# A change to a kernel

A Trainium2 kernel in raw Bass. Each change is traced through the code before it is run; then its result is given, and at the end why.

## The inputs

From the reference program:

~~~python
D_MODEL = 1024
BATCH = 1
SEQ = 2048
DEPTH = 1
CHUNK = 64
Q_BLOCK = 128
MLA_HEADS = 8
MLA_NOPE = 64
MLA_ROPE = 32
MLA_V = 64
MLA_Q_RANK = 256
MLA_KV_RANK = 128
ROPE_THETA = 10000.0
D_MLA = MLA_HEADS * MLA_V
HG_HEADS = 4
HG_DK = 128
HG_DV = 128
D_HG = HG_HEADS * HG_DV
D_MIX = D_MLA + D_HG
IN_SIZES = (MLA_Q_RANK, MLA_KV_RANK, MLA_ROPE, HG_HEADS * HG_DK, HG_HEADS * HG_DV, HG_HEADS * HG_DK, HG_HEADS * HG_DV)
IN_COLS = sum(IN_SIZES)
N_GROUPS = 4
EXPERTS_PER_GROUP = 8
N_EXPERTS = N_GROUPS * EXPERTS_PER_GROUP
TOP_K = 2
D_EXPERT = 512
MOE_BLOCK = 128
RMS_EPS = 1e-6
LN_EPS = 1e-5
ALPHA = (2.0 * DEPTH) ** 0.25
BETA = (8.0 * DEPTH) ** -0.25
kernel_name = "hybrid_mla_hgrn2_hiermoe_deepnorm"
~~~

The reference program's inputs, by name, type and shape:

~~~text
x: float32 [1, 2048, 1024]
positions: int32 [1, 2048]
w_in: float32 [1, 1024, 2464]
q_norm_g: float32 [1, 256]
w_uq: float32 [1, 256, 768]
kv_norm_g: float32 [1, 128]
w_ukv: float32 [1, 128, 1024]
mla_out_g: float32 [1, 512]
hg_lb_logits: float32 [2, 512]
hg_norm_g: float32 [1, 128]
w_out: float32 [1, 1024, 1024]
ln1_g: float32 [1, 1024]
ln1_b: float32 [1, 1024]
w_router_group: float32 [1, 1024, 4]
b_router_group: float32 [1, 4]
w_router_expert: float32 [1, 1024, 32]
b_router_expert: float32 [1, 32]
w1: float32 [1, 32, 1024, 512]
w3: float32 [1, 32, 1024, 512]
w2: float32 [1, 32, 512, 1024]
ln2_g: float32 [1, 1024]
ln2_b: float32 [1, 1024]
~~~

## The kernel

This version passes the check below. Parts that the changes do not touch are left out, as marked.

~~~python
from contextlib import ExitStack
import numpy as np
import concourse.bass as bass
from concourse import mybir
F32 = mybir.dt.float32
I32 = mybir.dt.int32
U32 = mybir.dt.uint32
F32R = mybir.dt.float32r
ALU = mybir.AluOpType
ACT = mybir.ActivationFunctionType
AX = mybir.AxisListType.X
P = 128
SEQ, DM = 2048, 1024
KT = DM // P
# ... lines 15 to 18 left out
NG, EPG = 4, 8
NE = NG * EPG
DE = 512
NT = SEQ // P
# ... lines 23 to 50 left out
CHOOSE, PLACE = 21, 16
# ... lines 52 to 57 left out
        self.op, self.cell, self.sem = op, cell, sem
# ... lines 59 to 65 left out
def since(eng, sem, count):
    if not isinstance(count, int) or count > 0:
        eng.wait_ge(sem, count)
# ... lines 69 to 122 left out
def phase_a(nc, t, d):
    with ExitStack() as ctx:
        sb = lambda name, shape, dt=F32: ctx.enter_context(nc.sbuf_tensor(name, shape, dt))
        sems = []
        def sem(name):
            sems.append(nc.alloc_semaphore(name))
            return sems[-1]
        psum = lambda name: ctx.enter_context(nc.psum_tensor(name, [P, 512], F32))
# ... lines 131 to 160 left out
        PAIR = ((B[0], B[1]), (U[0], U[1]))
# ... lines 162 to 188 left out
        with nc.Block() as block:
# ... lines 190 to 237 left out
            def _(pe):
                def project(out, w, cols, x, k):
                    pe.matmul(out, wh[w][:, k, cols], xh[x][:, k, :], start=(k == 0), stop=False)
                    pe.matmul(out, wh[w][:, k, cols], xl[x][:, k, :], start=False, stop=False)
                    return pe.matmul(out, wl[w][:, k, cols], xh[x][:, k, :], start=False, stop=(k == KT - 1))
# ... lines 243 to 385 left out
            def _(act):
# ... lines 387 to 465 left out
                def raws(j):
                    first, second = PAIR[j % 2]
# ... lines 468 to 501 left out
            def _(v):
# ... lines 503 to 523 left out
                def step(ins):
                    bounds[0] += 1
                    ins.then_inc(bound, 1)
                    v.wait_ge(bound, bounds[0])
# ... lines 528 to 546 left out
                def span(m, last):
# ... lines 548 to 585 left out
                    v.tensor_tensor(bc, bc, mid, ALU.subtract).then_inc(centred, 1)
# ... lines 587 to 729 left out
    half = next(x for x in range(2) if (n, i) in SCORES[k][x])
    before = SCORES[k][half][:SCORES[k][half].index((n, i))]
# ... lines 732 to 735 left out
        for half in range(2):
# ... lines 737 to 743 left out
def phase_b(nc, t, d):
    with ExitStack() as ctx:
        sb = lambda name, shape, dt=F32: ctx.enter_context(nc.sbuf_tensor(name, shape, dt))
        t["spent"] = []
        def sem(name):
            t["spent"].append(nc.alloc_semaphore(name))
            return t["spent"][-1]
        psum = lambda name, n=512: ctx.enter_context(nc.psum_tensor(name, [P, n], F32))
# ... lines 752 to 767 left out
        S = [psum(f"pS{i}") for i in range(4)]
# ... lines 769 to 774 left out
        exp_done = sem("exp_done"); turned = sem("turned"); t_hi = sem("t_hi"); t_lo = sem("t_lo"); weighed = sem("weighed")
# ... lines 776 to 791 left out
        with nc.Block() as block:
# ... lines 793 to 817 left out
            def _(pe):
# ... lines 819 to 841 left out
                def project(p):
                    kind, h, c = p
                    x, g = h % 2, h // 2 % 2
                    at = slice(c * 512, (c + 1) * 512)
                    if c == 0 and x == 0 and kind == "k":
                        pe.wait_ge(w_loaded[g], h // 4 * 48 + 48)
                    b = free_bank(S_AT["prep", p])
                    if c == 3 and h < 2:
                        pe.wait_ge(late, 5)
                    if kind == "k":
                        ins = pe.matmul(b[:], wk[:, g], t["ckvn"][:, at], start=True, stop=True)
                    elif kind == "q":
                        for k in range(2):
                            ins = pe.matmul(b[:], wq[:, g, k, x, :], t["cqn"][:, k, at], start=(k == 0), stop=(k == 1))
                    else:
                        for i in range(4):
                            ins = pe.matmul(b[:, i * P:(i + 1) * P], t["ckvn"][:, (4 * c + i) * P:(4 * c + i + 1) * P],
                                            wv[:, g], start=True, stop=True)
                    ins.then_inc(prep, 1)
# ... lines 861 to 876 left out
                def turn(u):
# ... lines 878 to 885 left out
                    ins.then_inc(turned, 1)
# ... lines 887 to 905 left out
                def fold(n):
                    pe.wait_ge(o_copied, n + 1)
                    for i in range(2):
                        ins = pe.matmul(O[n % 2][:, 2 * P + i * VD:2 * P + (i + 1) * VD], oT[:, n % 2, i * P:(i + 1) * P], t["stack"][:],
                                        start=True, stop=True)
                    ins.then_inc(o_folded, 1)
# ... lines 912 to 927 left out
            def _(act):
                for c in range(4):
                    act.wait_ge(folded, c + 1)
                    for x in range(2):
                        half = slice(64 - 64 * x, 128 - 64 * x)
                        nc.scalar.copy(kh[half, x, c * 512:(c + 1) * 512], S[c][half, :]).then_inc(rope_copied, 1)
                def copy(p):
                    kind, h, c = p
                    m, at = PREP_NO[p], slice(c * 512, (c + 1) * 512)
                    b = S[S_AT["prep", p] % 4]
                    act.wait_ge(prep, m + 1)
                    if kind == "q":
                        half, no = slice(h % 2 * 64, h % 2 * 64 + 64), chunk_no(p)
                        if no >= 2:
                            act.wait_ge(q_lo, no - 1)
                        nc.scalar.copy(qst[half, no % 2], b[half, :]).then_inc(q_copied, 1)
                    elif kind == "k":
                        for x in range(2):
                            half = slice(x * 64, x * 64 + 64)
                            nc.scalar.copy(kh[half, key_slot(h + x), at], b[half, :]).then_inc(k_copied, 1)
                    else:
                        for x in range(2):
                            nc.scalar.copy(vs[:, (h + x) % 3, 4 * c:4 * c + 4, 0:VD],
                                           b[:].rearrange("p (i x c) -> p x i c", i=4, x=2)[:, x]).then_inc(v_hi, 1)
                def round_q(p):
# ... lines 953 to 955 left out
                    nc.scalar.copy(qh[:, no % QRING], qst[:, no % 2]).then_inc(q_hi, 1)
                def exp(n, i, j):
                    w, tile = width(n, i, j), 2 * n + i
                    if j == 0:
                        act.wait_ge(nmx_ready, tile + 1)
                        k = GROUP_OF[n]
                        if k >= 2:
                            act.wait_ge(turned, UNIT_AT[GROUPS[k - 1][0]])
# ... lines 964 to 967 left out
                def cast(u):
                    act.wait_ge(turned, u + 1)
# ... lines 970 to 972 left out
                    nc.scalar.copy(ph[:, u % RING, 0:w], T[u % NTB][:, 0:w]).then_inc(t_hi, 1)
                def copy_o(n):
# ... lines 975 to 977 left out
                    nc.scalar.copy(oT[:, n % 2], O[n % 2][:, 0:2 * P]).then_inc(o_copied, 1)
# ... lines 979 to 1002 left out
            def _(pool):
                for no in range(NQC):
                    pool.wait_ge(q_hi, no + 1)
                    nc.gpsimd.tensor_tensor(ql[:, no % QRING], qst[:, no % 2], qh[:, no % QRING].bitcast(F32), ALU.subtract).then_inc(q_lo, 1)
# ... lines 1007 to 1012 left out
            def _(v):
# ... lines 1014 to 1016 left out
                def rope_rest(c):
                    for x in range(2):
                        half, at = slice(64 - 64 * x, 128 - 64 * x), slice(c * 512, (c + 1) * 512)
                        v.wait_ge(rope_copied, 2 * c + 1 + x)
                        v.tensor_tensor(kl[half, x, at], S[c][half, :], kh[half, x, at].bitcast(F32), ALU.subtract).then_inc(rope_lo, 1)
# ... lines 1022 to 1039 left out
                def split_k(p):
                    kind, h, c = p
                    at, b = slice(c * 512, (c + 1) * 512), S[S_AT["prep", p] % 4]
                    for x in range(2):
                        half = slice(x * 64, x * 64 + 64)
                        v.wait_ge(k_copied, K_AT[PREP_NO[p]] + 1 + x)
                        v.tensor_tensor(kl[half, key_slot(h + x), at], b[half, :], kh[half, key_slot(h + x), at].bitcast(F32),
                                        ALU.subtract).then_inc(k_lo, 1)
                def split_v(p):
# ... lines 1049 to 1051 left out
                    for x in range(2):
                        rows = vs[:, (h + x) % 3, 4 * c:4 * c + 4]
                        v.tensor_tensor(rows[:, :, VD:2 * VD], b[:].rearrange("p (i x c) -> p x i c", i=4, x=2)[:, x],
                                        rows[:, :, 0:VD].bitcast(F32), ALU.subtract).then_inc(v_lo, 1)
# ... lines 1056 to 1075 left out
                def rest(u):
                    w = len(pair_halves(*UNITS[u])) * P
                    v.wait_ge(t_hi, u + 1)
                    v.tensor_tensor(pl[:, u % RING, 0:w], T[u % NTB][:, 0:w], ph[:, u % RING, 0:w].bitcast(F32),
                                    ALU.subtract).then_inc(t_lo, 1)
                def invert(n):
                    both = slice(2 * n, 2 * n + 2)
                    v.wait_ge(exp_done, EXP_AT[n][1] + PIECES[n][1])
                    v.tensor_reduce(rin[:, both], rsum[:, both], AX, ALU.add).then_inc(rs_ready, 1)
                    v.wait_ge(rs_ready, n + 1)
                    v.reciprocal(rin[:, both], rin[:, both]).then_inc(rin_ready, 1)
                def divide(n):
                    both = slice(2 * n, 2 * n + 2)
# ... lines 1089 to 1092 left out
                    v.tensor_tensor(a[:, n % 4], O[n % 2][:, 2 * P:2 * P + 2 * VD].rearrange("p (i c) -> p i c", i=2),
                                    rin[:, both].unsqueeze(2).broadcast_to([P, 2, VD]), ALU.mult).then_inc(a_ready, 1)
# ... lines 1095 to 1109 left out
def choose(v, go, t, s, pair, w):
    logits = t["lg"][:, pair, :]
# ... lines 1112 to 1130 left out
    go(v.tensor_tensor(s["both"][:], t["oh"][:, 0, pair, :], t["oh"][:, 1, pair, :], ALU.add))
    go(v.tensor_tensor(t["de"][:, pair], s["m2"][:], s["m1"][:], ALU.subtract))
def ranked(v, go, t, s, ranks, w):
    for i in range(w):
        go(v.tensor_tensor(s["rk"][:, i], ranks[:, 0, i], t["carry"][:], ALU.add))
        go(v.tensor_tensor(t["carry"][:], ranks[:, 1, i], t["carry"][:], ALU.add))
def spots(v, go, t, s, pair, w):
    four = lambda a: a.unsqueeze(3).broadcast_to([P, 2, w, P])
    go(v.tensor_tensor(s["pr"][:], t["oh"][:, :, pair, :], s["rk"][:].unsqueeze(1).broadcast_to([P, 2, w, NE]), ALU.mult))
# ... lines 1140 to 1146 left out
    go(v.tensor_copy(t["q"][:, :, pair], s["qq"][:]))
    go(v.tensor_tensor(t["at_row"][:, :, pair, :], t["rows"][:, R_BLOCK:R_BLOCK + P].unsqueeze(1).unsqueeze(1).broadcast_to([P, 2, w, P]),
                       four(s["sl"][:]), ALU.is_equal))
    go(v.tensor_tensor(t["at_tok"][:, :, pair, :], t["at_row"][:, :, pair, :].bitcast(F32),
                       t["token"][:, pair].unsqueeze(1).unsqueeze(3).broadcast_to([P, 2, w, P]), ALU.mult))
def route_scratch(sb, w):
    return {n: sb(f"r{w}_{n}", [P] + shape) for n, shape in (
        ("gmax", [w]), ("geq", [w, NG]), ("ix", [w]), ("eq", [w, NE]), ("e1", [w, NE]), ("e2", [w, NE]), ("m1", [w]), ("m2", [w]), ("both", [w, NE]),
        ("rk", [w, NE]), ("pr", [2, w, NE]), ("sl", [2, w]), ("qq", [2, w]), ("ranks", [2, w, NE]))}
class Chain:
    def __init__(self, eng, sem, base):
        self.eng, self.sem, self.base, self.n = eng, sem, base, 0
# ... lines 1159 to 1162 left out
def phase_c(nc, t, d):
    with ExitStack() as ctx:
        sb = lambda name, shape, dt=F32: ctx.enter_context(nc.sbuf_tensor(name, shape, dt))
        sem = lambda name: ctx.enter_context(nc.semaphore(name))
        psum = lambda name, n=512: ctx.enter_context(nc.psum_tensor(name, [P, n], F32))
        wr, rb, ga = (t[n] for n in ("wr", "rb", "ga"))
        g1 = sb("g1", [P, DM]); b1 = sb("b1", [P, DM])
        c_loaded = sem("c_loaded")
# ... lines 1171 to 1178 left out
        ah = sb("anT_hi", [P, 2, 4, P], F32R); al = sb("anT_lo", [P, 2, 4, P], F32R)
        hp = sb("hp", [P, 2, DM])
        st = sb("st", [P, 2, 2, 6])
# ... lines 1182 to 1188 stand in the diff
        L = psum("cL")
        r_loaded = sem("r_loaded"); x_loaded = sem("xc_loaded")
# ... lines 1191 to 1197 stand in the diff
        hd = d["h"].rearrange("(s i p) n -> s i p n", p=P, i=2)
        STEPS = NT // 2
        held = sem("hold_c")
        rs = route_scratch(sb, 2)
        r_consts = sem("route_consts"); routed = sem("route_steps"); cleared = sem("carry_cleared"); counted = sem("pair_counted")
        GROUP = CHOOSE + PLACE
        pair_at = lambda p: slice(2 * p, 2 * p + 2) if isinstance(p, int) else bass.ds(2 * p, 2)
# ... lines 1205 to 1208 left out
        def rows_of(m):
            return t["rts_first"] if isinstance(m, int) and m == 0 else rts
        def words(n):
            if n < 4:
                return t["wo_raw"][:, n]
            return hp[:, n - 4] if n < 6 else hT[:, n - 6].rearrange("p k n -> p (k n)")
        def steps(eng, step):
            step(0, True, False)
            step(1, False, False)
            with eng.Fori(2, STEPS - 1) as m:
                step(m, False, False)
            step(STEPS - 1, False, True)
        with nc.Block() as block:
            @block.sync
            def _(sp):
# ... lines 1224 to 1229 left out
                for name, src in (("wr", d["w_router"].rearrange("(k p) n -> p k n", p=P)), ("rb", d["b_router"].broadcast_to([P, NG + NE]))):
                    sp.dma_start(t[name][:], src).then_inc(c_loaded, 16)
                sp.dma_start(xs[:], xd[0]).then_inc(x_loaded, 16)
                sp.dma_start(g1[:], d["ln1_g"].broadcast_to([P, DM])).then_inc(g_loaded, 16)
                sp.dma_start(b1[:], d["ln1_b"].broadcast_to([P, DM])).then_inc(g_loaded, 16)
                for name in ("rows", "before", "token"):
                    sp.dma_start(t[name][:], d[name]).then_inc(r_consts, 16)
                def step(m, last):
                    if not last and (not isinstance(m, int) or m > 0):
                        sp.wait_ge(rl_ready, m * 2 + 2)
                        sp.dma_start(rts[:], rT[:, :, bass.ds((m + 1) * 2 * P, 2 * P)]).then_inc(r_loaded, 16)
                    if not last:
                        sp.wait_ge(a_norm, m * 2 + 2)
                        sp.dma_start(ap[:], ad[m + 1]).then_inc(a_loaded, 16)
                    for i in range(2):
                        if i == 1 and not last:
                            sp.wait_ge(res, m * 4 + 4)
                            sp.dma_start(xs[:], xd[m + 1]).then_inc(x_loaded, 16)
                        sp.wait_ge(h_ready, m * 2 + 1 + i)
                        sp.dma_start(hd[m, i], hp[:, i]).then_inc(stored[i], 16)
                        sp.dma_start(zd[m, i], hp[:, i]).then_inc(stored[i], 16)
                step(0, False)
                with sp.Fori(1, STEPS - 1) as m:
                    step(m, False)
                step(STEPS - 1, True)
                for i in range(2):
                    sp.wait_ge(stored[i], 32 * STEPS)
            @block.tensor
            def _(pe):
                def share(m, i, part):
                    if part == 1 and (not isinstance(m, int) or m > 0):
                        pe.wait_ge(res, m * 4 + 2 * i - 2)
                    opening = i == 0 and part == 1 and isinstance(m, int) and m == 0
                    if i == 0 and part == 0 and isinstance(m, int) and m == 0:
                        pe.wait_ge(wl_ready, 8)
                    hi, lo = (ah, al) if part == 0 else (rh, rl)
                    pe.wait_ge(ah_ready if part == 0 else rh_ready, m * 2 + i + 1)
                    pe.wait_ge(al_ready if part == 0 else rl_ready, m * 2 + i + 1)
                    for half in range(2):
                        at = slice(half * 512, (half + 1) * 512)
                        for k in range(4):
                            if opening and half == 0:
                                pe.wait_ge(wl_ready, k + 1)
                            w = wh[:, 4 * part + k, at], wl[:, 4 * part + k, at]
                            for n, (x, y) in enumerate(((hi, w[0]), (lo, w[0]), (hi, w[1]))):
                                ins = pe.matmul(M[2 * i + half][:], x[:, i, k, :], y, start=(part == 1 and k == 0 and n == 0),
# ... lines 1276 to 1286 stand in the diff
                        pe.wait_ge(ah_ready, m * 2 + i)
                        pe.wait_ge(al_ready, m * 2 + i)
                    for k in range(4):
                        ins = pe.transpose(A[0][:, k * P:(k + 1) * P], an[:, i, k * P:(k + 1) * P], t["ident"][:])
# ... lines 1291 to 1314 stand in the diff
                    turn_a(0, 0)
                    turn_a(0, 1)
# ... lines 1317 to 1343 stand in the diff
                    if isinstance(m, int) and m == 0:
                        act.wait_ge(t["rts_first_loaded"], 16)
                    else:
                        act.wait_ge(r_loaded, m * 16)
# ... lines 1348 to 1356 stand in the diff
                            act.wait_ge(a_sum, m * 2 + i)
                        act.wait_ge(a_loaded, m * 16 + 16)
                        nc.scalar.activation(an[:, i, :], ap[:, i, :], ACT.Square,
                                             accum_out=ass[:, i:i + 1]).then_inc(a_sum, 1)
                    act.wait_ge(a_sum, m * 2 + 2)
                    if not first:
                        act.wait_ge(a_rs, m)
                    nc.scalar.activation(ars[:], ass[:], ACT.Sqrt, scale=1.0 / 512, bias=t["cols"][:, C_REPS:C_REPS + 1]).then_inc(a_root, 1)
                def norm_a(m, first):
                    act.wait_ge(a_rs, m + 1)
                    for i in range(2):
# ... lines 1368 to 1379 stand in the diff
                        act.wait_ge(aggr, m * 2 + 1 + i)
# ... lines 1381 to 1388 stand in the diff
                            act.wait_ge(h_shifted, m * 2 + i + 1)
                            act.wait_ge(rstd_ready, m * 2 + i + 1)
# ... lines 1391 to 1397 stand in the diff
                        split_r(0, 1)
                        measure_a(0, True)
                        norm_a(0, True)
                        act.wait_ge(ga_loaded, 16)
                    act.wait_ge(w_loaded[n], 16)
                    if k < 4:
                        nc.scalar.activation(wh[:, k], words(n), ACT.Copy, scale=ga[:, k:k + 1]).then_inc(wh_ready, 1)
# ... lines 1405 to 1411 stand in the diff
                    pool.wait_ge(h_scaled, m * 2 + i + 1)
                    nc.gpsimd.tensor_tensor(hp[:, i], hp[:, i], b1[:], ALU.add).then_inc(h_ready, 1)
                pool.wait_ge(g_loaded, 32)
                with pool.Fori(0, STEPS - 1) as m:
                    for i in range(2):
                        shift(m, i)
                shift(STEPS - 1, 0)
            @block.vector
# ... lines 1420 to 1431 stand in the diff
                def split_a(m, i):
                    v.wait_ge(ah_ready, m * 2 + i + 1)
                    v.tensor_tensor(al[:, i], A[0][:].rearrange("p (k n) -> p k n", k=4), ah[:, i].bitcast(F32),
                                    ALU.subtract).then_inc(al_ready, 1)
                def invert(m):
                    v.wait_ge(a_root, m + 1)
# ... lines 1438 to 1446 stand in the diff
                        v.wait_ge(mixed, m * 2 + 1 + i)
                        v.wait_ge(x_loaded, m * 16 + 16)
                        if not first:
                            v.wait_ge(stored[i], m * 32)
                            v.wait_ge(h_turned, m * 4 + 2 * i - 2)
# ... lines 1452 to 1457 stand in the diff
                        v.wait_ge(stats, m * 4 + 2 * i + 2)
                        hold(v, m * 2 + i)
                        v.bn_aggr(mv[:, i, :], st[:, i]).then_inc(aggr, 1)
                        if first and i == 0:
                            v.wait_ge(g_loaded, 32)
                        v.wait_ge(aggr, m * 2 + i + 1)
                        v.scalar_tensor_tensor(hp[:, i], hp[:, i], mv[:, i, 0:1], g1[:], ALU.subtract, ALU.mult).then_inc(h_shifted, 1)
# ... lines 1465 to 1471 left out
                            v.wait_ge(h_ready, NT - 1)
                            v.scalar_tensor_tensor(hp[:, i], hp[:, i], rstd[:, i:i + 1], b1[:], ALU.mult, ALU.add).then_inc(h_ready, 1)
# ... lines 1474 to 1493 stand in the diff
                        split_r(0, 1)
                        invert(0)
                        v.wait_ge(ga_loaded, 16)
                    v.wait_ge(wh_ready, n + 1)
                    if k < 4:
                        v.scalar_tensor_tensor(wl[:, k], words(n), ga[:, k:k + 1], wh[:, k].bitcast(F32),
                                               ALU.mult, ALU.subtract).then_inc(wl_ready, 1)
                    else:
# ... lines 1502 to 1516 stand in the diff
        sem = lambda name: ctx.enter_context(nc.semaphore(name))
        rows = t["rows"]
        s = route_scratch(sb, LATE)
        gexp, ee = sb("d_exps", [P, NT, NG]), sb("ee", [P, NT])
# ... lines 1521 to 1528 left out
        rk = ctx.enter_context(nc.psum_tensor("dW", [P, 2, LATE, NE], F32))
        tk = ctx.enter_context(nc.psum_tensor("dT", [P, 512], F32))
        sh = ctx.enter_context(nc.psum_tensor("dS", [P, 512], F32))
        xr = ctx.enter_context(nc.psum_tensor("dX", [P, 512], F32))
        listed = sem("d_listed"); copied = sem("residual_copied"); steps = sem("dve_d_steps"); exps = sem("d_exps_done"); ranks = sem("d_ranks")
# ... lines 1534 to 1536 left out
        at = {}
        nc.clear_and_free_semaphores(t["spent"])
        with nc.Block() as block:
            @block.vector
            def _(v):
                go = Chain(v, steps, 0)
                def step(ins, name=None):
                    go(ins)
                    if name:
                        at[name] = go.n
                rest = slice(NBP, 2 * NRP)
                for name in ("tok", "home", "share"):
                    v.memset(t[name][:, rest], 0)
                choose(v, go, t, s, late, LATE)
                at["both"], at["de"] = go.n - 1, go.n
                v.wait_ge(ranks, 1)
# ... lines 1553 to 1556 left out
                step(v.tensor_tensor_scan(bend[:], t["ones"][:, 0:NE], nblk[:], 0.0, ALU.mult, ALU.add))
                step(v.tensor_tensor(bbeg[:], bend[:], nblk[:], ALU.subtract))
                spots(v, go, t, s, late, LATE)
                every = lambda a: a.unsqueeze(1).unsqueeze(1).broadcast_to([P, 2, NT, NE])
# ... lines 1561 to 1601 left out
                step(v.tensor_tensor_scan(order[:, 3:], t["ones"][:, 0:NRP], tails[:], 0.0, ALU.mult, ALU.add))
# ... lines 1603 to 1611 left out
                step(v.tensor_copy(t["share"][:, used], sh[:, used]))
                step(v.tensor_tensor(t["share"][:, used], sh[:, NBP:2 * NBP], t["share"][:, used], ALU.add))
            @block.scalar
            def _(act):
                act.wait_ge(steps, at["both"])
# ... lines 1617 to 1620 left out
            def _(pe):
                pe.wait_ge(steps, at["both"])
                b = s["both"][:].rearrange("p n e -> p (n e)")
                pe.matmul(rk[:, 0].rearrange("p n e -> p (n e)"), t["before"][:], b, start=True, stop=True)
                pe.matmul(rk[:, 1].rearrange("p n e -> p (n e)"), t["ones"][:], b, start=True, stop=True).then_inc(ranks, 1)
# ... lines 1626 to 1639 left out
            def _(pool):
                pool.wait_ge(idx_ready, 1)
                Hold("add", t["cell"], t["hold_e"])(nc.gpsimd, 0)
                nc.gpsimd.indirect_dma_start(out=t["xg"][:, 0], out_offset=None, in_=d["h"],
                                             in_offset=bass.IndirectOffsetOnAxis(ap=t["idx"][:, 0:1], axis=0)).then_inc(gathered, 16)
            @block.sync
            def _(sp):
                for name, k in (("w1", KT), ("w3", KT), ("w2", DE // P)):
                    src = d[name][0]
                    with sp.Fori(0, 1) as zero:
                        sp.dma_start(t[name + "_raw"][:, bass.ds(zero + k, k)].bitcast(F32), src).then_inc(t[name + "_loaded"], 16)
                sp.dma_start(d["z"][SEQ:SEQ + P], d["h"][0:P]).then_inc(copied, 16)
                sp.wait_ge(copied, 16)
def phase_e(nc, t, d):
    with ExitStack() as ctx:
        sb = lambda name, shape, dt=F32: ctx.enter_context(nc.sbuf_tensor(name, shape, dt))
        sem = lambda name: ctx.enter_context(nc.semaphore(name))
        psum = lambda name, n=512: ctx.enter_context(nc.psum_tensor(name, [P, n], F32))
# ... lines 1658 to 1689 left out
        with ExitStack() as banks:
            banks.enter_context(nc.psum_tensor("f_room", [P, 3 * 512], F32))
# ... lines 1692 to 1722 left out
        def cell(eng, name, r):
# ... lines 1724 to 1752 left out
        with nc.Block() as block:
            @block.sync
            def _(sp):
                def load(w, e, side):
                    sp.dma_start(w.words(side).bitcast(F32), w.src[bass.ds(e, 1)].rearrange("o p k n -> p (o k) n")).then_inc(w.loaded[side], 16)
# ... lines 1758 to 1770 left out
                for name, src in (("g2", "ln2_g"), ("b2", "ln2_b")):
                    sp.dma_start(t[name][:], d[src].broadcast_to([P, DM])).then_inc(t["ln2_loaded"], 16)
# ... lines 1773 to 1792 left out
            def _(pool):
                hold = Hold("add", t["cell"], held)
                def hold_tail(before):
                    pool.wait_ge(t_held, before)
                    nc.gpsimd.tensor_tensor(t["cell"][:, 5:6], t["cell"][:, 4:5], t["cell"][:, 4:5], ALU.add).then_inc(t_held, 1)
                def gather(r, side, before):
# ... lines 1799 to 1804 left out
                    nc.gpsimd.indirect_dma_start(out=xg[:, side], out_offset=None, in_=d["h"],
                                                 in_offset=bass.IndirectOffsetOnAxis(ap=idx[:, 2 * side:2 * side + 1], axis=0)).then_inc(gathered, 16)
                def gather_tail(r, side, lo, scattered):
# ... lines 1808 to 1810 left out
                    nc.gpsimd.indirect_dma_start(out=xgt[:], out_offset=None, in_=d["h"],
                                                 in_offset=bass.IndirectOffsetOnAxis(ap=idx[0:TAIL, 2 * side + 1:2 * side + 2], axis=0)).then_inc(t_gathered, 16)
# ... lines 1813 to 1837 left out
                nc.gpsimd.indirect_dma_start(out=yt, out_offset=None, in_=d["h"],
                                             in_offset=bass.IndirectOffsetOnAxis(ap=idx[0:TAIL, 1:2], axis=0)).then_inc(t_stored, 16)
# ... lines 1840 to 1857 left out
            def _(pe):
# ... lines 1859 to 1882 left out
                def first(r, tails):
# ... lines 1884 to 1935 left out
                def second_tail(r, lo, turned, hi=w2.hi):
                    low = rest(w2, r)
                    pe.wait_ge(xl_ready, turned)
# ... lines 1939 to 1953 left out
                def turn_up_tail(lo, turned):
                    pe.wait_ge(t_sum, summed(lo, "up"))
                    pe.wait_ge(xs_lo, turned + 1)
# ... lines 1957 to 1982 left out
            def _(act):
                def x_part(r):
                    for n in range(2):
                        act.wait_ge(x_turned, r * 2 + 1 + n)
                        nc.scalar.copy(xh[:, 4 * n:4 * n + 4, :], four(X[n][:])).then_inc(xh_ready, 1)
                def split_hi(w, r, side, free, count):
# ... lines 1989 to 1991 left out
                    for half in range(2):
                        at = slice(half * (w.k // 2), (half + 1) * (w.k // 2))
                        nc.scalar.copy(w.hi[:, at], w.words(side)[:, at].bitcast(F32)).then_inc(w.hi_ready if half else w.hi_half, 1)
                def split_first(r, side, half):
# ... lines 1996 to 2000 left out
                    nc.scalar.copy(w1.hi[:, at], w1.words(side)[:, at].bitcast(F32)).then_inc(w1.hi_ready if half else w1.hi_half, 1)
                def x_tail(lo):
                    act.wait_ge(t_turned, lo + 2)
                    act.wait_ge(t_h, lo * len(H_DONE) + 1)
                    nc.scalar.copy(xs[:, :, 0:TAIL], eight(Z[:])).then_inc(xs_hi, 1)
# ... lines 2006 to 2011 left out
                def y_tail(lo):
# ... lines 2013 to 2015 left out
                    nc.scalar.copy(yt[:, 512:], X[1][TAIL:P, :]).then_inc(t_y_low, 1)
                def u_part(r):
# ... lines 2018 to 2020 left out
                    nc.scalar.copy(uh, four(U[:])).then_inc(uh_ready, 1)
                def u_tail(lo):
                    act.wait_ge(t_up_turned, lo + 2)
                    act.wait_ge(t_y, lo + 1)
                    nc.scalar.copy(us[:, :, 0:TAIL], four(Z[:, 0:K2 * TAIL])).then_inc(us_hi, 1)
                def h_tail(lo):
                    act.wait_ge(t_h, h_done(lo, "h1"))
                    act.wait_ge(t_up_turned, lo + 1)
                    nc.scalar.copy(upt[:], H1[TAIL:P, :]).then_inc(t_low, 1)
# ... lines 2030 to 2032 left out
                    nc.scalar.copy(gpt[:], H3[TAIL:P, :]).then_inc(t_low, 1)
# ... lines 2034 to 2053 left out
                def close(last, prior):
                    end = Tails(act, last + 1)
                    def last_words(side):
# ... lines 2057 to 2059 left out
                        for half in range(2):
                            at = slice(half * (K2 // 2), (half + 1) * (K2 // 2))
                            nc.scalar.copy(last_hi[:, at], w2.words(side)[:, at].bitcast(F32)).then_inc(w2.hi_ready if half else w2.hi_half, 1)
# ... lines 2063 to 2068 left out
                    nc.scalar.copy(gp[:], g2[:]).then_inc(gain_ready, 1)
# ... lines 2070 to 2099 left out
            def _(v):
# ... lines 2101 to 2103 left out
                def x_part(r):
                    for n in range(2):
                        v.wait_ge(xh_ready, r * 2 + 1 + n)
                        v.tensor_tensor(xl[:, 4 * n:4 * n + 4, :], four(X[n][:]), xh[:, 4 * n:4 * n + 4, :].bitcast(F32),
                                        ALU.subtract).then_inc(xl_ready, 1)
# ... lines 2109 to 2141 left out
                    v.tensor_scalar(gcol[:], t["share"][:, bass.ds(r, 1)], 1.0, None, ALU.mult).then_inc(gate_ready, 1)
                def h_tail(r, lo):
                    v.wait_ge(t_sum, lo * len(SUM) + 1)
                    v.tensor_scalar(gcolt[:], t["share"][0:TAIL, bass.ds(NRP + r, 1)], 1.0, None, ALU.mult).then_inc(t_sum, 1)
# ... lines 2146 to 2324 left out
~~~

## The check

Each version is built for the chip and then run in the instruction-level simulator with its race detector on. The run must end, and the outputs must be finite and agree with the reference within bounds. A version can fail by a data race, a semaphore race, a deadlock, NaN or inf, wrong values, a read of memory that it has not written, or a refusal by the build. The simulator fills memory that was never written with NaN and refuses most reads of bytes that still belong to an earlier tile. The race detector takes semaphore waits and drains, with what follows from them, as order. Queue order serves between TensorE's matmuls and transposes, except in the row-tile case below; on another engine it does not order a compute instruction's write after an earlier compute instruction's read, whatever the distance. It also counts as data races, when nothing orders them, two engines on one PSUM bank and 32-partition quadrant, reads included; two matmuls from different row tiles of one tiling mode into one bank and quadrant; and two Pool instructions in which different Q7 cores both read or both write the same 16 partitions, the cores being counted from each operand's start partition. A wait on an engine's compute instruction covers its earlier compute instructions. Most reads of SBUF or PSUM bytes last written under another tensor's name are refused, padding included.

## Change 1, to the kernel above

~~~diff
--- before.py
+++ after.py
@@ -1182,7 +1182,10 @@
         mv = sb("mv", [P, 2, 2])
         sd = sb("sd", [P, 2])
         rstd = sb("rstd", [P, 2])
-        hT = sb("hT", [P, 2, KT, P])
+        with ExitStack() as staging:
+            hT = staging.enter_context(nc.sbuf_tensor("hT", [P, 2, KT, P], F32))
+        hTh = sb("hT_hi", [P, KT, 2, P], F32R); hTl = sb("hT_lo", [P, KT, 2, P], F32R)
+        ws = sb("wr_split", [P, KT, P], F32R); lgT = sb("lg_turned", [P, 2 * P])
         A = [psum(f"cA{i}") for i in range(1)]
         M = [psum(f"cM{i}") for i in range(4)]
         H = [psum(f"cH{i}") for i in range(2)]
@@ -1191,7 +1194,8 @@
         a_loaded = sem("a_loaded"); g_loaded = sem("ln1_loaded"); a_sum = sem("a_sum"); a_root = sem("a_root"); a_rs = sem("a_rs"); a_norm = sem("a_norm"); a_turned = sem("a_turned"); ah_ready = sem("ah_ready"); al_ready = sem("al_ready"); rh_ready = sem("rh_ready"); rl_ready = sem("rl_ready"); wh_ready = sem("wh_ready"); wl_ready = sem("wl_ready")
         mixed = sem("mixed"); res = sem("res"); stats = sem("stats"); aggr = sem("aggr"); root = sem("root"); rstd_ready = sem("rstd_ready")
         h_shifted = sem("h_shifted"); h_scaled = sem("h_scaled"); h_ready = sem("h_ready"); stored = [sem("h_stored0"), sem("h_stored1")]
-        h_turned = sem("h_turned"); hT_dve = sem("hT_dve"); hT_act = sem("hT_act"); l_done = sem("l_done"); l_ready = sem("l_ready")
+        h_turned = sem("h_turned"); hT_lo = sem("hT_lo_ready"); hT_hi = sem("hT_hi_ready"); l_done = sem("l_done"); l_ready = sem("l_ready")
+        l_out = sem("l_out"); l_folded = sem("l_folded"); ws_cleared = sem("ws_cleared"); ws_hi = sem("ws_hi_ready"); ws_lo = sem("ws_lo_ready")
         rT = d["rT"].rearrange("(h p) n -> p h n", p=P)
         xd = d["x"][0].rearrange("(s i p) n -> s p i n", p=P, i=2)
         ad = d["a"].rearrange("(s i p) n -> s p i n", p=P, i=2)
@@ -1276,11 +1280,6 @@
                                                 stop=(part == 0 and k == 3 and n == 2))
                     if part == 0:
                         ins.then_inc(mixed, 1)
-                def project(m, i):
-                    share(m, i, 1)
-                    if i == 0:
-                        turn_a(m, 1)
-                    share(m, i, 0)
                 def turn_a(m, i):
                     pe.wait_ge(a_norm, m * 2 + i + 1)
                     if i > 0 or not isinstance(m, int) or m > 0:
@@ -1291,24 +1290,30 @@
                     ins.then_inc(a_turned, 1)
                 def route(n, i):
                     pe.wait_ge(h_ready, n + 1)
-                    pe.wait_ge(hT_dve, n)
-                    pe.wait_ge(hT_act, n)
+                    since(pe, hT_lo, n * 2)
                     for half in range(2):
                         for k in range(4):
                             ins = pe.transpose(H[half][:, k * P:(k + 1) * P], hp[:, i, (4 * half + k) * P:(4 * half + k + 1) * P], t["ident"][:])
                         ins.then_inc(h_turned, 1)
-                def logits(n, i):
-                    pe.wait_ge(hT_dve, n + 1)
-                    pe.wait_ge(hT_act, n + 1)
-                    pe.wait_ge(l_ready, n + 1)
+                def logits(p):
+                    pe.wait_ge(hT_lo, p * 4 + 4)
                     for k in range(KT):
-                        ins = pe.matmul(L[:, 0:NG + NE], hT[:, i, k, :], wr[:, k, :], start=(k == 0), stop=(k == KT - 1))
+                        pair = lambda x: x[:, k].rearrange("p i n -> p (i n)")
+                        pe.matmul(L[:, 0:2 * P], ws[:, k, :], pair(hTh), start=(k == 0), stop=False)
+                        ins = pe.matmul(L[:, 0:2 * P], ws[:, k, :], pair(hTl), start=False, stop=(k == KT - 1))
                     ins.then_inc(l_done, 1)
+                def fold(p):
+                    pe.wait_ge(l_out, p + 1)
+                    since(pe, l_ready, p)
+                    for i in range(2):
+                        ins = pe.matmul(L[:, 256 + i * (NG + NE):256 + (i + 1) * (NG + NE)], lgT[:, i * P:(i + 1) * P],
+                                        t["stack"][:, 0:NG + NE], start=True, stop=True)
+                    ins.then_inc(l_folded, 1)
                 def ranks(p):
                     pe.wait_ge(routed, p * GROUP + CHOOSE - 1)
                     both = rs["both"][:].rearrange("p n e -> p (n e)")
-                    pe.matmul(L[:, 64:64 + 2 * NE], t["before"][:], both, start=True, stop=True)
-                    pe.matmul(L[:, 64 + 2 * NE:64 + 4 * NE], t["ones"][:], both, start=True, stop=True).then_inc(counted, 1)
+                    pe.matmul(L[:, 384:384 + 2 * NE], t["before"][:], both, start=True, stop=True)
+                    pe.matmul(L[:, 384 + 2 * NE:384 + 4 * NE], t["ones"][:], both, start=True, stop=True).then_inc(counted, 1)
                 def begin():
                     share(0, 0, 1)
                     share(0, 1, 1)
@@ -1317,27 +1322,29 @@
                     share(0, 0, 0)
                     share(0, 1, 0)
                     route(0, 0)
-                def step(m, first):
+                def step(m):
                     turn_a(m, 0)
-                    project(m, 0)
-                    if not first:
-                        logits(m * 2 - 2, 0)
-                        route(m * 2 - 1, 1)
-                        if not isinstance(m, int) or m > 1:
-                            ranks(m - 2)
-                    project(m, 1)
-                    if not first:
-                        logits(m * 2 - 1, 1)
+                    share(m, 0, 1)
+                    turn_a(m, 1)
+                    share(m, 0, 0)
+                    route(m * 2 - 1, 1)
+                    share(m, 1, 1)
+                    if not isinstance(m, int) or m > 1:
+                        ranks(m - 2)
+                    if isinstance(m, int):
+                        pe.wait_ge(ws_lo, 1)
+                    logits(m - 1)
+                    share(m, 1, 0)
                     route(m * 2, 0)
+                    fold(m - 1)
                 begin()
-                pe.wait_ge(c_loaded, 2 * 16)
-                step(1, False)
+                step(1)
                 pe.wait_ge(r_consts, 3 * 16)
                 with pe.Fori(2, STEPS) as m:
-                    step(m, False)
-                logits(NT - 2, 0)
+                    step(m)
                 route(NT - 1, 1)
-                logits(NT - 1, 1)
+                logits(STEPS - 1)
+                fold(STEPS - 1)
             @block.scalar
             def _(act):
                 def split_r(m, i):
@@ -1348,9 +1355,13 @@
                         act.wait_ge(mixed, m * 2 + i - 1)
                     nc.scalar.copy(rh[:, i], rows_of(m)[:, :, i * P:(i + 1) * P]).then_inc(rh_ready, 1)
                 def turned(n, i):
-                    act.wait_ge(h_turned, 2 * n + 2)
-                    act.wait_ge(l_done, n)
-                    nc.scalar.copy(hT[:, i, 4:8, :], H[1][:].rearrange("p (k n) -> p k n", k=4)).then_inc(hT_act, 1)
+                    for half in range(2):
+                        act.wait_ge(h_turned, 2 * n + 1 + half)
+                        nc.scalar.copy(hTh[:, 4 * half:4 * half + 4, i, :], H[half][:].rearrange("p (k n) -> p k n", k=4)).then_inc(hT_hi, 1)
+                def out(p):
+                    act.wait_ge(l_done, p + 1)
+                    since(act, l_folded, p)
+                    nc.scalar.copy(lgT[:], L[:, 0:2 * P]).then_inc(l_out, 1)
                 def measure_a(m, first):
                     for i in range(2):
                         if not first or i > 0:
@@ -1368,12 +1379,18 @@
                         if not first:
                             act.wait_ge(a_turned, m * 2)
                         nc.scalar.activation(an[:, i, :], ap[:, i, :], ACT.Copy, scale=ars[:, i:i + 1]).then_inc(a_norm, 1)
+                def split_a(m, i, first):
+                    act.wait_ge(a_turned, m * 2 + 1 + i)
+                    if not first:
+                        act.wait_ge(mixed, m * 2 + i - 1)
+                    nc.scalar.copy(ah[:, i], A[0][:].rearrange("p (k n) -> p k n", k=4)).then_inc(ah_ready, 1)
                 def step(m, first, last):
-                    for i in range(2):
-                        act.wait_ge(a_turned, m * 2 + 1 + i)
-                        if not first:
-                            act.wait_ge(mixed, m * 2 + i - 1)
-                        nc.scalar.copy(ah[:, i], A[0][:].rearrange("p (k n) -> p k n", k=4)).then_inc(ah_ready, 1)
+                    split_a(m, 0, first)
+                    if not first:
+                        turned(m * 2 - 2, 0)
+                    split_a(m, 1, first)
+                    if not first:
+                        turned(m * 2 - 1, 1)
                     if not last:
                         measure_a(m + 1, False)
                     for i in range(2):
@@ -1381,8 +1398,6 @@
                         if not first:
                             act.wait_ge(rstd_ready, m * 2)
                         nc.scalar.activation(sd[:, i:i + 1], mv[:, i, 1:2], ACT.Sqrt, bias=t["cols"][:, C_LEPS:C_LEPS + 1]).then_inc(root, 1)
-                        if i == 0 and not first:
-                            turned(m * 2 - 1, 1)
                         if not last:
                             split_r(m + 1, i)
                         if i == 0 or not last:
@@ -1391,7 +1406,12 @@
                             nc.scalar.activation(hp[:, i], hp[:, i], ACT.Copy, scale=rstd[:, i:i + 1]).then_inc(h_scaled, 1)
                         if i == 0 and not last:
                             norm_a(m + 1, False)
-                    turned(m * 2, 0)
+                        if i == 0 and not first:
+                            out(m - 1)
+                    if first:
+                        act.wait_ge(c_loaded, 2 * 16)
+                        act.wait_ge(ws_cleared, 1)
+                        nc.scalar.copy(ws[:, :, 0:NG + NE], wr[:]).then_inc(ws_hi, 1)
                 split_r(0, 0)
                 for n, k in enumerate(W_ORDER):
                     if n == 4:
@@ -1405,7 +1425,9 @@
                     else:
                         nc.scalar.copy(wh[:, k], words(n)).then_inc(wh_ready, 1)
                 steps(act, step)
+                turned(NT - 2, 0)
                 turned(NT - 1, 1)
+                out(STEPS - 1)
             @block.gpsimd
             def _(pool):
                 def shift(m, i):
@@ -1420,12 +1442,15 @@
             def _(v):
                 hold = Hold("memset", t["cell"], held)
                 def turned(n, i):
-                    v.wait_ge(h_turned, 2 * n + 1)
-                    v.wait_ge(l_done, n)
-                    v.tensor_copy(hT[:, i, 0:4, :], H[0][:].rearrange("p (k n) -> p k n", k=4)).then_inc(hT_dve, 1)
-                def logged(n):
-                    v.wait_ge(l_done, n + 1)
-                    v.tensor_tensor(t["lg"][:, bass.ds(n, 1), :], L[:, 0:NG + NE].unsqueeze(1), rb[:].unsqueeze(1), ALU.add).then_inc(l_ready, 1)
+                    for half in range(2):
+                        at = slice(4 * half, 4 * half + 4)
+                        v.wait_ge(hT_hi, 2 * n + 1 + half)
+                        v.tensor_tensor(hTl[:, at, i, :], H[half][:].rearrange("p (k n) -> p k n", k=4), hTh[:, at, i, :].bitcast(F32),
+                                        ALU.subtract).then_inc(hT_lo, 1)
+                def logged(p):
+                    v.wait_ge(l_folded, p + 1)
+                    v.tensor_tensor(t["lg"][:, pair_at(p), :], L[:, 256:256 + 2 * (NG + NE)].rearrange("p (i n) -> p i n", i=2),
+                                    rb[:].unsqueeze(1).broadcast_to([P, 2, NG + NE]), ALU.add).then_inc(l_ready, 1)
                 def split_r(m, i):
                     v.wait_ge(rh_ready, m * 2 + i + 1)
                     v.tensor_tensor(rl[:, i], rows_of(m)[:, :, i * P:(i + 1) * P], rh[:, i].bitcast(F32), ALU.subtract).then_inc(rl_ready, 1)
@@ -1438,9 +1463,15 @@
                     v.reciprocal(ars[:], ars[:]).then_inc(a_rs, 1)
                 def step(m, first, last):
                     split_a(m, 0)
-                    split_a(m, 1)
+                    if not first:
+                        turned(m * 2 - 2, 0)
                     go = None
                     if not isinstance(m, int) or m > 1:
+                        logged(m - 2)
+                    split_a(m, 1)
+                    if not isinstance(m, int) or m > 1:
+                        v.wait_ge(l_ready, m - 1)
+                        v.memset(t["cell"][:, 1:2], 0.0)
                         go = Chain(v, routed, (m - 2) * GROUP)
                         choose(v, go, t, rs, pair_at(m - 2), 2)
                     for i in range(2):
@@ -1452,6 +1483,8 @@
                         for half in range(2):
                             sl = slice(half * 512, (half + 1) * 512)
                             v.scalar_tensor_tensor(hp[:, i, sl], xs[:, i, sl], ALPHA, M[2 * i + half][:], ALU.mult, ALU.add).then_inc(res, 1)
+                        if i == 0 and not first:
+                            turned(m * 2 - 1, 1)
                         for half in range(2):
                             v.wait_ge(res, m * 4 + 2 * i + half + 1)
                             v.bn_stats(st[:, i, half, :], hp[:, i, half * 512:(half + 1) * 512]).then_inc(stats, 1)
@@ -1474,20 +1507,18 @@
                         if i == 0 and not first:
                             if go is not None:
                                 v.wait_ge(counted, m - 1)
-                                go(v.tensor_copy(rs["ranks"][:], L[:, 64:64 + 4 * NE].rearrange("p (a n e) -> p a n e", a=2, n=2)))
-                            logged(m * 2 - 2)
-                            turned(m * 2 - 1, 1)
+                                go(v.tensor_copy(rs["ranks"][:], L[:, 384:384 + 4 * NE].rearrange("p (a n e) -> p a n e", a=2, n=2)))
                             if go is not None:
                                 ranked(v, go, t, rs, rs["ranks"], 2)
                                 spots(v, go, t, rs, pair_at(m - 2), 2)
                                 assert go.n == GROUP
                         if not last:
                             split_r(m + 1, i)
-                    if not first:
-                        logged(m * 2 - 1)
-                    turned(m * 2, 0)
+                    if first:
+                        v.wait_ge(ws_hi, 1)
+                        v.tensor_tensor(ws[:, :, 64:64 + NG + NE], wr[:], ws[:, :, 0:NG + NE].bitcast(F32), ALU.subtract).then_inc(ws_lo, 1)
                 v.memset(t["carry"][:], 0.0).then_inc(cleared, 1)
-                v.memset(t["cell"][:, 1:2], 0.0).then_inc(l_ready, 1)
+                v.memset(ws[:].bitcast(F32), 0.0).then_inc(ws_cleared, 1)
                 split_r(0, 0)
                 for n, k in enumerate(W_ORDER):
                     if n == 4:
@@ -1502,15 +1533,15 @@
                         v.tensor_tensor(wl[:, k], words(n), wh[:, k].bitcast(F32), ALU.subtract).then_inc(wl_ready, 1)
                 v.wait_ge(cleared, 1)
                 step(0, True, False)
-                v.wait_ge(c_loaded, 2 * 16)
                 step(1, False, False)
                 v.wait_ge(r_consts, 3 * 16)
                 with v.Fori(2, STEPS - 1) as m:
                     step(m, False, False)
                 step(STEPS - 1, False, True)
-                logged(NT - 2)
+                turned(NT - 2, 0)
+                logged(STEPS - 2)
                 turned(NT - 1, 1)
-                logged(NT - 1)
+                logged(STEPS - 1)
 def phase_d(nc, t, d):
     with ExitStack() as ctx:
         sb = lambda name, shape, dt=F32: ctx.enter_context(nc.sbuf_tensor(name, shape, dt))
~~~

### Trace

1. Hunks in order.
   - Allocation: `hT` moves into a closed `ExitStack` named `staging`. New tensors are `hTh` and `hTl` (8 KiB per partition each), `ws` (4 KiB) and `lgT` (1 KiB).
   - Semaphores: `hT_dve`/`hT_act` become `hT_lo`/`hT_hi`. New ones are `l_out`, `l_folded`, `ws_cleared`, `ws_hi` and `ws_lo`.
   - PE: `project` goes. `route` waits on `hT_lo`. `logits` works per pair into `L[:, 0:256]`, new `fold` writes `L[:, 256:328]`, and `ranks` moves to `L[:, 384:512]`. `step` is reordered.
   - ACT: `turned` copies both halves of H. New `out` reads L, `split_a` is split out, and a hi copy fills `ws`.
   - Pool: unchanged.
   - DVE: `turned` subtracts, `logged` works per pair, the order inside `step` moves, and `ws` gets a memset and a lo part.
   - Tail: `turned`, `logged`, `out` and `fold` are adapted.

2. Staging bytes. `hT` is 2·8·128·4 = 8192 bytes, and so is `hTh`. If `hTh` takes the released bytes, it covers exactly the weight words that `words(6)` and `words(7)` read under the name `hT`. Could `hTh` be written before those reads end? ACT writes it after `act.wait_ge(h_turned, 2 * n + 1 + half)`. That increment follows `route(0, 0)`, which PE issues after `pe.wait_ge(wl_ready, 8)`. All eight `wl` steps are then complete. `hTh` is written before it is read, so the name rule is kept as well. The space total cannot be formed, since most allocations are left out.

3. `ws` contents. DVE clears it and increments `ws_cleared`. ACT waits for that and for `c_loaded` 32, then copies columns 0:36. DVE waits `ws_hi` 1 and writes 64:100. PE waits `ws_lo` 1 in the integer step 1, before `logits(0)`. Columns 36:64 and 100:128 stay zero, so no NaN enters.

4. Arithmetic. `logits` contracts 128 rows of `ws[:, k, :]` with 256 columns, giving [128, 256], which is 1 KiB of one bank. Rows 0:36 hold the hi product and rows 64:100 the lo product, for `hTh` plus `hTl`. `fold` takes `lgT[:, i*P:(i+1)*P]` against `t["stack"][:, 0:36]`. In phase B that tensor folds 128 rows to `VD` columns. Its contents and dtype are on lines left out, but a fold of row c with row 64+c is what both uses need. Columns 256:328 and 384:512 do not overlap. Each `start=True` falls outside the contiguous `logits` group, so no accumulation is cut.

5. H banks, n = 1. `route(1, 1)` waits `hT_lo` 2, meaning both subtractions of `turned(0, 0)`. DVE reads each half only after ACT's `hT_hi`. PE's next writes come after the DVE reads, and those come after ACT's. The H banks are ordered.

6. Counts in a middle trip, m = 3.
   - PE `route(5)` needs `hT_lo` 10, which is `turned(4, 0)`, placed after `split_a(3, 0)` on both engines. `route(4)` ran in step 2, so this is reachable.
   - `ranks(1)` needs `choose(1)`. That needs `l_ready` 2 from `logged(1)`, which needs `l_folded` 2 from `fold(1)` at the end of PE step 2.
   - `logits(2)` needs `hT_lo` 12 from `turned(5, 1)`. On DVE that sits after the i = 0 `res` writes, which need `mixed` 7, given by `share(3, 0, 0)`.
   - `fold(2)` needs `l_out` 3 from `out(2)`, which needs `l_done` 3.
   
   No cycle shows. The first trip (m = 1) skips `ranks` and `logged`. The tail gives `hT_lo` 32 for `logits(7)` and `l_ready` 7 for `fold(7)`, with `logged(6)` issued before it. The counts close.

7. L bank, m = 2, from the start. DVE `logged(0)` reads 256:328 after `l_folded` 1. PE next touches L in `ranks(0)`, which waits `routed` 20. Those increments come from DVE work after `v.wait_ge(l_ready, m - 1)`, so this read is finished. ACT's read in `out(0)` is covered by `fold(0)`'s wait on `l_out` 1.

8. After `ranks(0)`, PE increments `counted` and issues `logits(1)`. Its only wait is `pe.wait_ge(hT_lo, p * 4 + 4)`, here 8. The eighth increment comes from DVE `turned(3, 1)`, placed right after the i = 0 `res` writes. DVE then runs `bn_stats`, `bn_aggr` and the shift. Only afterwards does it run `v.wait_ge(counted, m - 1)` and `go(v.tensor_copy(rs["ranks"][:], L[:, 384:384 + 4 * NE]...))`. Is that read of bank L ordered against `logits(1)` writing `L[:, 0:2 * P]`?
   - From the PE side, `hT_lo` 8 is posted by an instruction earlier than the copy, so it says nothing about the copy.
   - From the DVE side, `counted` 1 is posted by `ranks(0)`, which precedes `logits(1)`, so it does not cover the matmuls.
   - An indirect path would need DVE to learn of `l_done` 2 or of a later compute instruction of PE. ACT learns of either no sooner than in `out(1)`, after the i = 0 root, the scale and `norm_a(3)`. Those earlier ACT increments therefore carry nothing about it.
   - Lines 1465 to 1471 are left out and unchanged. The printed lines show no wait there on `l_done`.

9. What ordered this before. The old `logits` had `pe.wait_ge(l_ready, n + 1)`. The old DVE step put `logged(m * 2 - 2)` after the ranks copy, so the second `logits` of the step was held until the copy had finished. The diff removes that wait from `logits` and puts `l_ready` on `fold`, with the count of the previous pair. Nothing takes its place. The columns are disjoint, but the output of `logits` spans all 128 partitions, so bank and quadrants coincide. The Trainium skill, on PSUM bank collisions, says disjoint columns of one bank and quadrant still collide and that the guard must be by bank.

10. A second pair in the same place. ACT `out(1)` reads `L[:, 0:2 * P]` after `l_done` 2 and `l_folded` 1. Neither depends on the DVE ranks copy, and `a_rs` inside `norm_a` is not shown to either. Two engines reading one bank also count. `fold(1)` writes L after `l_out` 2 and `l_ready` 1, and `l_ready` 1 came before the copy. Its path through `route(4, 0)` needs `h_ready` 5, which on the printed lines does not need the copy either.

11. Weighing. Staging, `ws`, the H banks and the counts hold on the printed lines. Each trip from m = 2 leaves the DVE ranks copy unordered with the PE `logits` writes in bank L, and with ACT's `out` read. That gap is in the synchronisation itself, whatever the speeds. The forecast is a data race on the PSUM bank `cL`, met first in step 2.

Verdict before the run: it fails with a data race (chance of passing: 6 in 100).

### Result

The version failed with a data race.

~~~text
PsumBankConflict: PSUM bank conflict (core 0): DVE READ(cL) and the earlier PE WRITE(cL) both use PSUM bank 7, partitions 0-31, and nothing orders them: the earlier instruction is PE instruction #7632 and engine DVE is only synchronized with PE instructions through #7616.
Prior Instruction I-14556 :  PE Matmult out=[dt.float32@cL_set:[[512, 128], [1, 256]]] in=[dt.float32r@hT_lo_set+1792:[[2048, 128], [1, 256]], dt.float32r@wr_split_set+896:[[1024, 128], [1, 128]]] start_tensor_calc=False stop_tensor_calc=True tile_size=(128, 128) tile_position=(0, 0)  update:S[l_done]++1
Current Instruction I-15237 : DVE TensorCopy wait:S[pair_counted]>=R[DVE_tmp_15056] out=[dt.float32@r2_ranks_set:[[128, 128], [1, 128]]] in=[dt.float32@cL_set+384:[[512, 128], [1, 128]]]  update:S[route_steps]++1
~~~

## Trying a fix

Step 8 found it: the prior Matmult (`hT_lo_set+1792`, `wr_split_set+896`, updating `l_done`) is the k = 7 `hTl` matmul of `logits`; the current TensorCopy, waiting on `pair_counted`, is the DVE ranks copy. `logits` needs a wait for that copy, `routed` increment CHOOSE + 1 of its group.

~~~diff
--- before.py
+++ after.py
@@ -1332,4 +1332,5 @@
                     if not isinstance(m, int) or m > 1:
                         ranks(m - 2)
+                        pe.wait_ge(routed, (m - 2) * GROUP + CHOOSE + 1)
                     if isinstance(m, int):
                         pe.wait_ge(ws_lo, 1)
~~~

`logits` now starts after the copy; ACT's `out` follows through `l_done`, which closes the pair of step 10 too. The copy needs `counted` and i = 0 work fed by PE instructions before the new wait, so no cycle shows. The count 22 rests on `choose` making 21 steps, as `ranks` and phase D both assume. Left-out lines and trips the run never reached remain the risk, a smaller weight than the printed ordering. Chance of passing: 85 in 100.

The patched version passed the check.

The run confirms that the added `routed` wait orders the pair, and that the check finds no second fault behind it; it was not run on a chip. The patch cures. From step 2 on, `logits(m - 1)` and `share(m, 1, 0)` can no longer run beside DVE's work between `turned(m * 2 - 1, 1)` and the ranks copy; the `hT_lo` wait already held them behind the work before that. Issuing that copy before `turned(m * 2 - 1, 1)` would likely let the `hT_lo` wait cover it, untested. The forecast says of 21 steps: "as `ranks` and phase D both assume"; phase D reads `go.n` and assumes no 21.

## Why change 1 failed

The deciding rule, in the check's text and on the Trainium skill's PSUM page, is that two engines on one bank and quadrant collide even at disjoint columns. Before the change, `pe.wait_ge(l_ready, n + 1)` in `logits`, with `logged(m * 2 - 2)` placed after the copy, kept them apart. By that page a chip whose accesses overlap raises an error and colliding reads mostly return wrong data.

The trace in hindsight. The forecast was right. Steps 8 and 9 decided it and hold. Step 8 leaned on left-out DVE lines for the absence of an `l_done` wait; the message settles that none orders the pair. Step 10's further pairs, ACT `out` and PE `fold` against the copy, rest partly on unseen lines and were not reported by the failing run. In the patched version both follow the copy, since `out` waits for `l_done` and PE issues `fold` after the new wait. Step 4 left the contents of `t["stack"]` open; the passing run bears out that they fit the new `fold`. Step 11's "met first in step 2" is likely: the message shows only a register count, and the loop opens at 2.

To carry over. When a change reorders stages that share a PSUM bank and moves a wait from one matmul group to another, list every read or write of that bank by another engine on the same quadrants, disjoint columns included, and check that waits order each one against each matmul group. It may come before the group or after it; where it comes first, the group must wait, directly or through other waits, on an increment posted by that access, or by a later compute instruction or drain of its engine.
